# A change to a kernel

A Trainium2 kernel in Tile. Each change is traced through the code before it is run; then its result is given, and at the end why.

## The inputs

From the reference program:

~~~python
D_MODEL = 1024
BATCH = 1
SEQ = 256
DEPTH = 2
MEM_LEN = 256
HEAD_DIM = 64
SELF_WIDTH = 3 * D_MODEL // 4
N_MOBA_HEADS = SELF_WIDTH // HEAD_DIM
N_DIFF_HEADS = SELF_WIDTH // (2 * HEAD_DIM)
N_MEM_HEADS = 4
MEM_WIDTH = N_MEM_HEADS * HEAD_DIM
A_IN = 3 * SELF_WIDTH + MEM_WIDTH
B_IN = SELF_WIDTH + MEM_WIDTH
D_FF = 4 * D_MODEL
MOBA_BLOCK = 256
MOBA_TOPK = 3
Q_BLOCK = 128
MOBA_Q_CHUNK = 32
ROPE_THETA = 10000.0
EPS = 1e-6
NEG = -1e30
N_A_LAYERS = DEPTH // 2
N_B_LAYERS = DEPTH - N_A_LAYERS
kernel_name = "yoco_diffattn_moba_hybrid"
_drawn_inputs = setup_inputs
def setup_inputs(seed: int = 0) -> dict:
    key = jax.random.key(seed)
    ks = iter(jax.random.split(key, 40))
    def nrm(shape, scale):
        return jax.random.normal(next(ks), shape, jnp.float32) * scale
    def gain(shape):
        return 1.0 + nrm(shape, 0.02)
    NA, NBL, D = N_A_LAYERS, N_B_LAYERS, D_MODEL
    return {
        "x": nrm((BATCH, SEQ, D), 1.0),
        "mem": nrm((BATCH, MEM_LEN, D), 1.0),
        "a_norm_attn": gain((NA, D)),
        "a_w_in": nrm((NA, D, A_IN), D ** -0.5),
        "a_lambda": nrm((NA, 4, HEAD_DIM), 0.1),
        "a_subln": gain((NA, 2 * HEAD_DIM)),
        "a_mem_norm": gain((NA, D)),
        "a_w_mem_kv": nrm((NA, D, 2 * MEM_WIDTH), D ** -0.5),
        "a_w_out": nrm((NA, D, D), D ** -0.5),
        "a_norm_mlp": gain((NA, D)),
        "a_w_up": nrm((NA, D, D_FF), D ** -0.5),
        "a_w_down": nrm((NA, D_FF, D), D_FF ** -0.5),
        "kv_norm": gain((D,)),
        "w_kv": nrm((D, 2 * SELF_WIDTH), D ** -0.5),
        "b_norm_attn": gain((NBL, D)),
        "b_w_in": nrm((NBL, D, B_IN), D ** -0.5),
        "b_mem_norm": gain((NBL, D)),
        "b_w_mem_kv": nrm((NBL, D, 2 * MEM_WIDTH), D ** -0.5),
        "b_w_out": nrm((NBL, D, D), D ** -0.5),
        "b_norm_mlp": gain((NBL, D)),
        "b_w_up": nrm((NBL, D, D_FF), D ** -0.5),
        "b_w_down": nrm((NBL, D_FF, D), D_FF ** -0.5),
        "final_norm": gain((D,)),
    }
def setup_inputs(seed=0):
    import zlib
    import numpy as np
    out = dict(_drawn_inputs(seed))
    spreads = {}
    factors = {'a_lambda': 6.217,
     'a_subln': 3.739,
     'a_mem_norm': 8.0,
     'a_norm_mlp': 3.319,
     'kv_norm': 8.0,
     'b_norm_attn': 8.0,
     'b_mem_norm': 8.0,
     'b_norm_mlp': 13.358,
     'final_norm': 7.987}
    for name, (base, spread) in spreads.items():
        noise = np.random.default_rng([zlib.crc32(name.encode()), seed]).standard_normal(out[name].shape)
        drawn = base * np.exp(spread * noise) if base else spread * noise
        out[name] = __import__('jax').numpy.asarray(drawn.astype(out[name].dtype))
    for name, factor in factors.items():
        out[name] = (out[name] * factor).astype(out[name].dtype)
    return out
~~~

## The kernel

This version passes the check below.

~~~python
import math
from contextlib import ExitStack
import concourse.bass as bass
import concourse.tile as tile
from concourse import mybir
from concourse._compat import with_exitstack
F32 = mybir.dt.float32
F32R = mybir.dt.float32r
BF = mybir.dt.bfloat16
I32 = mybir.dt.int32
AF = mybir.ActivationFunctionType
OP = mybir.AluOpType
AX = mybir.AxisListType
D, S, FF = 1024, 256, 4096
KT = D // 128
EPS = 1e-6
LAM0 = 0.8 - 0.6 * math.exp(0.0)
GAINS = ("a_norm_attn", "a_mem_norm", "a_norm_mlp", "kv_norm", "b_norm_attn", "b_mem_norm",
         "b_norm_mlp", "final_norm")
NCHUNK = 192
CW = 1024
NW = 8
@with_exitstack
def tile_hybrid(ctx: ExitStack, tc: tile.TileContext, xt, memt, wall, gains, subln, lam, trig, out):
    nc = tc.nc
    const = ctx.enter_context(tc.tile_pool(name="const", bufs=1))
    wts = ctx.enter_context(tc.tile_pool(name="wts", bufs=1))
    work = ctx.enter_context(tc.tile_pool(name="work", bufs=1))
    psum = ctx.enter_context(tc.tile_pool(name="psum", bufs=1, space=bass.MemoryType.PSUM))
    pools = {}
    def acc(name):
        return psum.tile([128, 512], F32, name=name, tag="acc", bufs=4)
    def tps(name):
        return psum.tile([128, 512], F32, name=name, tag="tps", bufs=2)
    def sps(name):
        return psum.tile([128, 512], F32, name=name, tag="sps", bufs=2)
    def atile(shape, name, tag, bufs, dt=F32):
        return pools["a"].tile(shape, dt, name=name, tag=tag, bufs=bufs)
    state = {"i": 0}
    def chunk(pieces=1, dma_pieces=1):
        i = state["i"]
        state["i"] += 1
        w = wts.tile([128, CW], F32, name="w", tag="w", bufs=4)
        h = wts.tile([128, CW], F32R, name="wh", tag="wh", bufs=NW)
        l = wts.tile([128, CW], F32R, name="wl", tag="wl", bufs=NW)
        n = CW // dma_pieces
        for p in range(dma_pieces):
            nc.sync.dma_start(w[:, p * n:(p + 1) * n], wall[i][:, p * n:(p + 1) * n])
        n = CW // pieces
        for p in range(pieces):
            s = slice(p * n, (p + 1) * n)
            nc.scalar.copy(h[:, s], w[:, s])
            nc.vector.tensor_sub(l[:, s], w[:, s], h[:, s].bitcast(F32))
        return h, l
    def split_scaled(src, gain, h, l):
        nc.scalar.activation(h, src, AF.Copy, scale=gain)
        nc.vector.scalar_tensor_tensor(l, src, gain, h.bitcast(F32), op0=OP.mult, op1=OP.subtract)
    def split_pair(name, tag, pool):
        ts = [pool.tile([128, KT, S], F32R, name=name + c, tag=tag + c, bufs=1) for c in "hl"]
        return [[t[:, k] for k in range(KT)] for t in ts]
    def split_norm(src, gname, name, tag, pool):
        h, l = split_pair(name, tag, pool)
        for k in range(KT):
            split_scaled(src[:, k], g[gname][:, k:k + 1], h[k], l[k])
        return h, l
    def mem_split(gname, st, first=False):
        hs, ls = [], []
        for a in range(2):
            w = wts.tile([128, 4, S], F32, name="mw", tag="w", bufs=4)
            h = wts.tile([128, 4, S], F32R, name="mh", tag="wh", bufs=NW)
            l = wts.tile([128, 4, S], F32R, name="ml", tag="wl", bufs=NW)
            if first and a == 0:
                nc.sync.dma_start(w[:, 0:2], memt[:, 0:2])
                yield
                nc.sync.dma_start(w[:, 2:4], memt[:, 2:4])
            else:
                nc.sync.dma_start(w, memt[:, 4 * a:4 * a + 4])
            for i in range(4):
                k = 4 * a + i
                split_scaled(w[:, i], g[gname][:, k:k + 1], h[:, i], l[:, i])
                hs.append(h[:, i])
                ls.append(l[:, i])
            for i in range(4):
                if st is not None:
                    st.add(w[:, i])
            yield
        yield hs, ls
    def rsqrt(ms, n, name):
        y = work.tile([128, n], F32, name=name, tag="rs_y", bufs=8)
        t = work.tile([128, n], F32, name=name + "t", tag="rs_t", bufs=4)
        q = work.tile([128, n], F32, name=name + "q", tag="rs_q", bufs=4)
        nc.vector.tensor_scalar(y.bitcast(I32), ms.bitcast(I32), -0.5, float(0x5F3759DF), op0=OP.mult, op1=OP.add)
        nc.vector.tensor_mul(t, y, y)
        nc.vector.tensor_mul(t, t, ms)
        nc.vector.scalar_tensor_tensor(q, t, -10.0 / 3.0, t, op0=OP.add, op1=OP.mult)
        nc.vector.scalar_tensor_tensor(y, q, 5.0, y, op0=OP.add, op1=OP.mult)
        nc.vector.scalar_tensor_tensor(t, y, -0.5 * 0.375 ** 2, y, op0=OP.mult, op1=OP.mult)
        nc.vector.tensor_mul(t, t, ms)
        nc.vector.tensor_scalar(t, t, 0.375, 1.5 * 0.375, op0=OP.mult, op1=OP.add)
        nc.vector.tensor_mul(y, y, t)
        return y
    class Stats:
        def __init__(self, name, early=KT):
            self.name, self.n, self.early, self.ps = name, 0, early, None
            self.acc = work.tile([128, S], F32, name=name + "acc", tag="sqa", bufs=2)
        def add(self, src):
            self.n += 1
            if self.n == 1:
                nc.scalar.activation(self.acc, src, AF.Square)
                return
            sq = work.tile([128, S], F32, name="sq", tag="sq", bufs=3)
            nc.scalar.activation(sq, src, AF.Square)
            if self.n > self.early:
                self.mm(sq, False, self.n == KT)
                return
            nc.gpsimd.tensor_tensor(self.acc, self.acc, sq, op=OP.add)
            if self.n == self.early and self.early < KT:
                self.mm(self.acc, True, False)
        def mm(self, src, start, stop):
            if self.ps is None:
                self.ps = tps(self.name + "_ss")
            for h in range(2):
                nc.tensor.matmul(self.ps[:, h:h + 1], src[:, h * 128:(h + 1) * 128], ones[:, 0:1],
                                 start=start and h == 0, stop=stop, skip_group_check=True)
        def rstd(self, pool=None):
            if self.early == KT:
                self.mm(self.acc, True, True)
            ms = work.tile([128, 2], F32, name=self.name + "_ms", tag="ms", bufs=4)
            nc.vector.tensor_scalar(ms, self.ps[:, 0:2], 1.0 / D, EPS, op0=OP.mult, op1=OP.add)
            return rsqrt(ms, 2, self.name)
    def stats(src, name):
        st = Stats(name)
        for k in range(KT):
            st.add(src[:, k])
        return st.rstd()
    def bcast(col, name):
        ps = tps(name + "_bc")
        for h in range(2):
            dg = work.tile([128, 128], F32, name="dg", tag="dg", bufs=2)
            nc.vector.tensor_scalar_mul(dg, ident, col[:, h:h + 1])
            nc.tensor.matmul(ps[:, h * 128:(h + 1) * 128], ones, dg, start=True, stop=True)
        o = work.tile([128, S], F32, name=name, tag="bc", bufs=1)
        nc.vector.tensor_copy(o, ps[:, 0:S])
        return o
    def nat_block(parts, ch=None):
        if ch is None:
            ch = [chunk() for _ in range(4)]
        pss = [acc("nat"), acc("nat")]
        for xh, xl, c0, c1 in parts:
            for k in range(KT):
                wh, wl = ch[k // 2]
                o = (k % 2) * 512
                for hf in range(2):
                    ts = slice(hf * 128, (hf + 1) * 128)
                    for i, (a, b) in enumerate(((xh, wh), (xl, wh), (xh, wl))):
                        nc.tensor.matmul(pss[hf][:, c0:c1], a[k][:, ts], b[:, o + c0:o + c1],
                                         start=(k == 0 and i == 0), stop=(k == KT - 1 and i == 2))
        return pss
    def evac(ps, hf, r, name, tag, pool):
        v = pool.tile([128, 512], F32, name=name, tag=tag, bufs=1)
        nc.scalar.activation(v, ps, AF.Copy, scale=r[:, hf:hf + 1])
        return v
    def rope(ps, hf, r, name):
        z = atile([128, 8, 64], name, "rope", 4)
        t = atile([128, 8, 64], name + "t", "ropet", 1)
        pv = ps.rearrange("p (h e) -> p h e", h=8)
        c = r[:, hf:hf + 1]
        def b(a):
            return a[:, None, :].to_broadcast([128, 8, a.shape[-1]])
        cos, sin = trig_t[:, hf, 0], trig_t[:, hf, 1]
        nc.vector.scalar_tensor_tensor(z, pv, c, b(cos), op0=OP.mult, op1=OP.mult)
        nc.vector.scalar_tensor_tensor(t[:, :, 0:32], pv[:, :, 32:64], c, b(sin[:, 0:32]), op0=OP.mult, op1=OP.mult)
        nc.vector.scalar_tensor_tensor(t[:, :, 32:64], pv[:, :, 0:32], c, b(sin[:, 32:64]), op0=OP.mult, op1=OP.mult)
        nc.vector.tensor_add(z, z, t)
        return z.rearrange("p h e -> p (h e)")
    def scores(srcs, causal, name):
        ps = tps(name + "qkT")
        for i, s in enumerate(srcs):
            nc.tensor.transpose(ps[:, i * 128:(i + 1) * 128], s, ident)
        qk = atile([128, 512], name + "qk", "qk", 2)
        nc.scalar.copy(qk, ps)
        mx = work.tile([128, 2, 2], F32, name=name + "mx", tag="mx", bufs=4)
        ss = work.tile([128, 2, 2], F32, name=name + "ss", tag="ss", bufs=4)
        n0 = 128 if causal else 256
        p = []
        for hd in range(2):
            r = slice(hd * 64, hd * 64 + 64)
            ps = sps(name + "s")
            for qb, (off, n) in enumerate(((0, n0), (n0, 256))):
                nc.tensor.matmul(ps[:, off:off + n], qk[r, qb * 128:(qb + 1) * 128], qk[r, 256:256 + n],
                                 start=True, stop=not causal)
                if causal:
                    nc.tensor.matmul(ps[:, off + n - 128:off + n], ident_b, mask_b, start=False, stop=True)
            if causal:
                nc.vector.reduce_max(mx[:, 0, hd:hd + 1], ps[:, 0:128], axis=AX.X)
                nc.vector.reduce_max(mx[:, 1, hd:hd + 1], ps[:, 128:384], axis=AX.X)
            else:
                nc.vector.reduce_max(mx[:, :, hd], ps.rearrange("p (q n) -> p q n", q=2), axis=AX.X)
            nc.vector.tensor_scalar_mul(mx[:, :, hd], mx[:, :, hd], -0.125)
            pt = atile([128, 512], name + "p", "p", 4)
            for qb, (off, n) in enumerate(((0, n0), (n0, 256))):
                nc.scalar.activation(pt[:, off:off + n], ps[:, off:off + n], AF.Exp, scale=0.125,
                                     bias=mx[:, qb, hd:hd + 1], accum_out=ss[:, qb, hd:hd + 1])
            p.append(pt)
        rs = work.tile([128, 2, 2], F32, name=name + "rs", tag="rs", bufs=8)
        nc.vector.reciprocal(rs, ss)
        return p, rs
    def p_transpose(p, n, name, on_act):
        ps = tps(name + "_ps")
        for i in range(n):
            nc.tensor.transpose(ps[:, i * 128:(i + 1) * 128], p[:, i * 128:(i + 1) * 128], ident)
        o = atile([128, 128 * n], name, f"pT{n}", 8 if n == 3 else 2)
        if on_act:
            nc.scalar.copy(o, ps[:, :n * 128])
        else:
            nc.vector.tensor_copy(o, ps[:, :n * 128])
        return o
    def finish_o(o, kt, ohl, gain):
        oh, ol = ohl
        ps = tps("oT")
        for qb in range(2):
            nc.tensor.transpose(ps[:, qb * 128:(qb + 1) * 128], o[:, qb], ident)
        if gain is None:
            nc.scalar.copy(oh[kt], ps[:, 0:S])
            nc.vector.tensor_sub(ol[kt], ps[:, 0:S], oh[kt].bitcast(F32))
        else:
            split_scaled(ps[:, 0:S], gain, oh[kt], ol[kt])
    def plain_T(p, causal, name):
        return [p_transpose(p[hd], 3 if causal else 4, f"{name}T{hd}", hd) for hd in range(2)]
    def plain_out(pT, rs, v, vcol, causal, kt, ohl, name):
        ps = tps(name + "_o")
        for qb in range(2):
            for hd in range(2):
                o = ps[:, qb * 128 + hd * 64:qb * 128 + hd * 64 + 64]
                vc = slice(vcol + hd * 64, vcol + hd * 64 + 64)
                if causal:
                    blks = ((0, 0),) if qb == 0 else ((1, 0), (2, 1))
                else:
                    blks = ((2 * qb, 0), (2 * qb + 1, 1))
                for i, (b, kb) in enumerate(blks):
                    nc.tensor.matmul(o, pT[hd][:, b * 128:(b + 1) * 128], v[kb][:, vc],
                                     start=(i == 0), stop=(i == len(blks) - 1))
        o = atile([128, 2, 128], name, "o", 3)
        nc.vector.tensor_tensor(o.rearrange("p a (b e) -> p (a b) e", b=2),
                                ps[:, 0:256].rearrange("p (c e) -> p c e", c=4),
                                rs.rearrange("p a b -> p (a b)")[:, :, None].to_broadcast([128, 4, 64]), op=OP.mult)
        finish_o(o, kt, ohl, None)
    def diff_T(p, rs, name, on_act):
        sr = work.tile([128, 2], F32, name="sr", tag="sr", bufs=3)
        nc.vector.reciprocal(sr, rs[:, :, 0])
        nc.vector.tensor_mul(sr, rs[:, :, 1], sr)
        nc.vector.tensor_scalar_mul(sr, sr, nlam)
        for qb, c in enumerate((slice(0, 128), slice(128, 384))):
            nc.vector.scalar_tensor_tensor(p[0][:, c], p[1][:, c], sr[:, qb:qb + 1], p[0][:, c],
                                           op0=OP.mult, op1=OP.add)
        return p_transpose(p[0], 3, name + "T", on_act)
    def diff_out(wT, rs, v, vcol, kt, ohl, name):
        vc = slice(vcol, vcol + 128)
        ps = tps(name + "_o")
        nc.tensor.matmul(ps[:, 0:128], wT[:, 0:128], v[0][:, vc], start=True, stop=True)
        nc.tensor.matmul(ps[:, 128:256], wT[:, 128:256], v[0][:, vc], start=True, stop=False)
        nc.tensor.matmul(ps[:, 128:256], wT[:, 256:384], v[1][:, vc], start=False, stop=True)
        o = atile([128, 2, 128], name, "o", 3)
        nc.vector.tensor_tensor(o, ps[:, 0:256].rearrange("p (a e) -> p a e", a=2),
                                rs[:, :, 0:1].to_broadcast([128, 2, 128]), op=OP.mult)
        ms = work.tile([128, 2], F32, name=name + "ms", tag="msq", bufs=3)
        for qb in range(2):
            dump = work.tile([128, 128], F32, name="dump", tag="dump", bufs=2)
            nc.scalar.activation(dump, o[:, qb], AF.Square, accum_out=ms[:, qb:qb + 1])
        nc.vector.tensor_scalar(ms, ms, 1.0 / 128, EPS, op0=OP.mult, op1=OP.add)
        rr = rsqrt(ms, 2, "rr")
        nc.vector.tensor_tensor(o, o, rr[:, :, None].to_broadcast([128, 2, 128]), op=OP.mult)
        finish_o(o, kt, ohl, sub8)
    def out_proj(ohl, order, state):
        oh, ol = ohl
        if "ps" not in state:
            state["ps"] = [acc("op") for _ in range(4)]
            state["n"] = 0
        last = state["n"] + len(order) == KT
        ch = {k: chunk() for k in order}
        def one(k, m, first, stop):
            wh, wl = ch[k]
            ws = slice(m * 128, (m + 1) * 128)
            o = state["ps"][m // 2][:, (m % 2) * S:(m % 2 + 1) * S]
            for i, (a, b) in enumerate(((wh, oh), (wl, oh), (wh, ol))):
                nc.tensor.matmul(o, a[:, ws], b[k], start=(first and m % 2 == 0 and i == 0),
                                 stop=(stop and i == 2), skip_group_check=True)
        if not last:
            for k in order:
                for m in range(8):
                    one(k, m, state["n"] == 0, False)
                state["n"] += 1
            return
        for b in range(4):
            for k in order:
                for m in (2 * b, 2 * b + 1):
                    one(k, m, False, k == order[-1])
            ps = state["ps"][b]
            for m in (2 * b, 2 * b + 1):
                nc.vector.tensor_add(xT[:, m], xT[:, m], ps[:, (m % 2) * S:(m % 2 + 1) * S])
    def mlp(gname, name, done=None):
        with tc.tile_pool(name=name + "p", bufs=1) as pools["m"]:
            mlp_body(gname, name, done)
    def mlp_body(gname, name, done):
        xh, xl = split_norm(xT, gname, name, "xn", work)
        r = stats(xT, name)
        rb = bcast(r, name + "rb")
        uh, ul = [pools["m"].tile([128, 32, S], F32R, name="u" + c, tag="u" + c, bufs=1) for c in "hl"]
        for b in range(16):
            ps = acc("up")
            for mi in range(2):
                wh, wl = [t.rearrange("p (k c) -> p k c", k=8) for t in chunk()]
                for k in range(KT):
                    for i, (a, bb) in enumerate(((wh, xh), (wl, xh), (wh, xl))):
                        nc.tensor.matmul(ps[:, mi * S:(mi + 1) * S], a[:, k], bb[k],
                                         start=(k == 0 and i == 0), stop=(k == KT - 1 and i == 2))
            u = pools["m"].tile([128, 2, S], F32, name="u", tag="u", bufs=3)
            nc.vector.scalar_tensor_tensor(u, ps.rearrange("p (a s) -> p a s", a=2), 0.0,
                                           rb[:, None, :].to_broadcast([128, 2, S]), op0=OP.max, op1=OP.mult)
            nc.scalar.activation(u, u, AF.Square)
            nc.scalar.copy(uh[:, 2 * b:2 * b + 2], u)
            nc.vector.tensor_sub(ul[:, 2 * b:2 * b + 2], u, uh[:, 2 * b:2 * b + 2].bitcast(F32))
        for m in range(8):
            ps = acc("down")
            for c in range(4):
                wh, wl = [t.rearrange("p (k c) -> p k c", k=8) for t in chunk()]
                for kk in range(8):
                    k = c * 8 + kk
                    for i, (a, bb) in enumerate(((wh, uh), (wl, uh), (wh, ul))):
                        nc.tensor.matmul(ps[:, 0:S], a[:, kk], bb[:, k], start=(k == 0 and i == 0),
                                         stop=(k == 31 and i == 2))
            nc.vector.tensor_add(xT[:, m], xT[:, m], ps[:, 0:S])
            if done is not None:
                done(m)
    def mixer(name, diff, rx, qx, kx, mkv):
        ohl = split_pair("o" + name, "o", pools["a"])
        def qk_block():
            if qx is kx:
                pss = nat_block([qx + (0, 512)])
            else:
                pss = nat_block([qx + (0, 256), kx + (256, 512)])
            return [rope(pss[hf], hf, rx, f"z{name}{hf}") for hf in range(2)]
        def v_block(n):
            if qx is kx or n == 0:
                pss = nat_block([kx + (0, 512)])
            else:
                pss = nat_block([kx + (0, 256), qx + (256, 512)])
            return [evac(pss[hf], hf, rx, f"v{n}{hf}", f"v{n}{hf}", pools["a"]) for hf in range(2)]
        def first(z, pr):
            c = (pr % 2) * 128
            return scores([z[hf][:, o + c:o + c + 128] for o in (0, 256) for hf in range(2)], True, f"{name}{pr}")
        def turn(prs, pr):
            if diff:
                return diff_T(*prs, f"{name}o{pr}", pr % 2), prs[1]
            return plain_T(prs[0], True, f"{name}o{pr}"), prs[1]
        def second(prs, pr, v):
            (diff_out if diff else causal_out)(*prs, v, (pr % 4) * 128, pr, ohl, f"{name}o{pr}")
        def causal_out(pT, rs, v, vcol, kt, ohl, nm):
            plain_out(pT, rs, v, vcol, True, kt, ohl, nm)
        def mfirst(jm):
            c = 256 + jm * 128
            m = jm * 128
            srcs = [v1[0][:, c:c + 128], v1[1][:, c:c + 128], mkv[0][:, m:m + 128], mkv[1][:, m:m + 128]]
            return scores(srcs, False, f"{name}m{jm}")
        def msecond(prs, jm):
            pT = plain_T(prs[0], False, f"{name}mo{jm}")
            plain_out(pT, prs[1], mkv, 256 + jm * 128, False, 6 + jm, ohl, f"{name}mo{jm}")
        st = {}
        z = qk_block()
        s4 = first(z, 4)
        s5 = first(z, 5)
        v1 = v_block(1)
        s4 = turn(s4, 4)
        s5 = turn(s5, 5)
        second(s4, 4, v1)
        second(s5, 5, v1)
        m0 = mfirst(0)
        m1 = mfirst(1)
        z = qk_block()
        msecond(m0, 0)
        s0 = first(z, 0)
        msecond(m1, 1)
        s1 = first(z, 1)
        z = qk_block()
        s0 = turn(s0, 0)
        s2 = first(z, 2)
        s1 = turn(s1, 1)
        s3 = first(z, 3)
        s2 = turn(s2, 2)
        s3 = turn(s3, 3)
        v0 = v_block(0)
        for pr, sc in enumerate((s0, s1, s2, s3)):
            second(sc, pr, v0)
        out_proj(ohl, (4, 5, 6, 7), st)
        out_proj(ohl, (0, 1, 2, 3), st)
    NG = len(GAINS)
    xT = const.tile([128, KT, S], F32, name="xT")
    g_all = const.tile([128, NG, KT], F32, name="g_all")
    g = {n: g_all[:, i] for i, n in enumerate(GAINS)}
    nc.sync.dma_start(g_all, gains)
    jp = const.tile([128, 128], I32, name="jp")
    nc.gpsimd.iota(jp, pattern=[[1, 128]], base=0, channel_multiplier=-1)
    ident = const.tile([128, 128], F32, name="ident")
    nc.vector.tensor_scalar(ident, jp, 0.0, None, op0=OP.is_equal)
    ident_b = const.tile([128, 128], BF, name="ident_b")
    nc.vector.tensor_scalar(ident_b, jp, 0.0, None, op0=OP.is_equal)
    mask_b = const.tile([128, 128], BF, name="mask_b")
    nc.vector.tensor_scalar(mask_b, jp, 0.0, -1e30, op0=OP.is_gt, op1=OP.mult)
    ones = const.tile([128, 128], F32, name="ones")
    nc.vector.memset(ones, 1.0)
    trig_t = const.tile([128, 2, 2, 64], F32, name="trig_t")
    sub8 = const.tile([128, 1], F32, name="sub8")
    lam_t = const.tile([128, 4, 64], F32, name="lam_t")
    nlam = const.tile([128, 1], F32, name="nlam")
    mr = const.tile([128, 2], F32, name="mr")
    def mem_evac(pss, name):
        return [evac(pss[hf], hf, mr, f"mkv{hf}", f"mkv{hf}", pools["a"]) for hf in range(2)]
    with tc.tile_pool(name="attnA", bufs=1) as pools["a"]:
        mst = Stats("mr")
        steps = mem_split("a_mem_norm", mst, True)
        next(steps)
        ch = [chunk(2, 2)]
        next(steps)
        ch += [chunk(2)]
        next(steps)
        ch += [chunk(), chunk()]
        mh, ml = next(steps)
        nc.sync.dma_start(xT[:, 0:4], xt[:, 0:4])
        nc.sync.dma_start(xT[:, 4:8], xt[:, 4:8])
        pss = nat_block([(mh, ml, 0, 512)], ch)
        nc.vector.tensor_copy(mr, mst.rstd())
        mkv = mem_evac(pss, "a")
        xa = tuple(split_norm(xT, "a_norm_attn", "xa", "xn", work))
        nc.sync.dma_start(trig_t, trig)
        nc.sync.dma_start(sub8, subln)
        nc.sync.dma_start(lam_t, bass.AP(tensor=lam.tensor, offset=lam.offset, ap=[[0, 128], [64, 4], [1, 64]]))
        ra = stats(xT, "ra")
        nc.vector.tensor_scalar_mul(sub8, sub8, 1.0 - LAM0)
        lt = work.tile([128, 2, 64], F32, name="lt")
        lv = lam_t.rearrange("p (a b) e -> p a b e", b=2)
        nc.vector.tensor_mul(lt, lv[:, :, 0], lv[:, :, 1])
        ls = work.tile([128, 2], F32, name="ls")
        nc.vector.reduce_sum(ls, lt, axis=AX.X)
        le = work.tile([128, 2], F32, name="le")
        nc.scalar.activation(le, ls, AF.Exp)
        nc.vector.tensor_sub(nlam, le[:, 1:2], le[:, 0:1])
        nc.vector.tensor_scalar_add(nlam, nlam, -LAM0)
        mixer("a", True, ra, xa, xa, mkv)
    mlp("a_norm_mlp", "ma")
    with tc.tile_pool(name="attnB", bufs=1) as pools["a"]:
        *_, (mh, ml) = mem_split("b_mem_norm", None)
        mkv = mem_evac(nat_block([(mh, ml, 0, 512)]), "b")
        kn = tuple(split_norm(xT, "kv_norm", "xk", "xn", work))
        qn = tuple(split_norm(xT, "b_norm_attn", "xq", "xq", pools["a"]))
        rx = stats(xT, "rx")
        mixer("b", False, rx, qn, kn, mkv)
    fin = {}
    def final_tile(k):
        if k == 0:
            fin["st"] = Stats("rf", KT - 1)
            fin["ps"] = [sps("fin"), acc("fin"), sps("fin"), acc("fin")]
        fin["st"].add(xT[:, k])
        xg = work.tile([128, S], F32, name="xg", tag="xg", bufs=2)
        nc.scalar.activation(xg, xT[:, k], AF.Copy, scale=g["final_norm"][:, k:k + 1])
        for hf in range(2):
            nc.tensor.transpose(fin["ps"][hf * 2 + k // 4][:, (k % 4) * 128:(k % 4 + 1) * 128],
                                xg[:, hf * 128:(hf + 1) * 128], ident)
    mlp("b_norm_mlp", "mb", final_tile)
    r = fin["st"].rstd()
    tail = ctx.enter_context(tc.tile_pool(name="tail", bufs=1))
    for i in range(4):
        hf, c = divmod(i, 2)
        y = tail.tile([128, 512], F32, name="y", tag="y", bufs=4)
        if c:
            nc.vector.tensor_scalar_mul(y, fin["ps"][i], r[:, hf:hf + 1])
        else:
            nc.scalar.activation(y, fin["ps"][i], AF.Copy, scale=r[:, hf:hf + 1])
        nc.sync.dma_start(out[hf, :, c * 512:(c + 1) * 512], y)
def _layout(inp):
    import numpy as np
    def tok(a):
        return a.reshape(S, KT, 128).transpose(2, 1, 0)
    def nat(w):
        n = w.shape[1] // 512
        return w.reshape(4, 2, 128, n, 512).transpose(3, 0, 2, 1, 4).reshape(n * 4, 128, CW)
    def outp(w):
        return w.reshape(8, 128, CW)[[4, 5, 6, 7, 0, 1, 2, 3]]
    def up(w):
        return w.reshape(KT, 128, 32, 128).transpose(2, 1, 0, 3).reshape(32, 128, CW)
    def down(w):
        return w.reshape(4, 8, 128, 8, 128).transpose(3, 0, 2, 1, 4).reshape(32, 128, CW)
    def mix(q, k, v, qm):
        qk = [np.concatenate([q[:, j * 256:(j + 1) * 256], k[:, j * 256:(j + 1) * 256]], axis=1) for j in range(3)]
        return nat(np.concatenate([qk[2], v[:, 512:], qm, qk[0], qk[1], v[:, :512]], axis=1))
    aw, bw, kv = inp["a_w_in"][0], inp["b_w_in"][0], inp["w_kv"]
    wall = np.concatenate([
        nat(inp["a_w_mem_kv"][0]), mix(aw[:, :768], aw[:, 768:1536], aw[:, 1536:2304], aw[:, 2304:]), outp(inp["a_w_out"][0]),
        up(inp["a_w_up"][0]), down(inp["a_w_down"][0]),
        nat(inp["b_w_mem_kv"][0]), mix(bw[:, :768], kv[:, :768], kv[:, 768:], bw[:, 768:]), outp(inp["b_w_out"][0]), up(inp["b_w_up"][0]), down(inp["b_w_down"][0])], axis=0)
    assert wall.shape == (NCHUNK, 128, CW)
    gains = np.stack([inp[n].reshape(KT, 128) for n in GAINS], axis=0).transpose(2, 0, 1)
    half = 32
    inv = (np.float32(1.0) / (np.float32(10000.0) ** (np.arange(half, dtype=np.float32) / np.float32(half))))
    ang = np.arange(S, dtype=np.float32)[:, None] * inv.astype(np.float32)[None, :]
    c, s = np.cos(ang).astype(np.float32), np.sin(ang).astype(np.float32)
    trig = np.stack([np.concatenate([c, c], 1), np.concatenate([-s, s], 1)], axis=1)
    trig = trig.reshape(2, 128, 2, 64).transpose(1, 0, 2, 3)
    return {
        "xt": tok(inp["x"]), "memt": tok(inp["mem"]), "wall": wall, "gains": gains,
        "subln": inp["a_subln"].reshape(128, 1), "lam": inp["a_lambda"].reshape(4, 64), "trig": trig,
    }
def kernel(**inputs):
    import numpy as np
    import concourse.bacc as bacc
    from concourse.bass_utils import run_bass_kernel_spmd
    inp = {k: np.asarray(v) for k, v in inputs.items()}
    arrays = {k: np.ascontiguousarray(v) for k, v in _layout(inp).items()}
    nc = bacc.Bacc("TRN2", target_bir_lowering=False, num_devices=1)
    args = [nc.dram_tensor(k, a.shape, mybir.dt.from_np(a.dtype), kind="ExternalInput").ap()
            for k, a in arrays.items()]
    out = nc.dram_tensor("out", (2, 128, D), F32, kind="ExternalOutput").ap()
    with tile.TileContext(nc, schedule_with_timeline_sim=True) as tc:
        tile_hybrid(tc, *args, out)
    r = run_bass_kernel_spmd(nc, [arrays], core_ids=[0])
    return np.asarray(r.results[0]["out"]).reshape(1, S, D)
~~~

## The check

Each version is built for the chip and then run in the instruction-level simulator with its race detector on. The run must end, and the outputs must be finite and agree with the reference within bounds. A version can fail by a data race, a semaphore race, a deadlock, NaN or inf, wrong values, a read of memory that it has not written, or a refusal by the build. The simulator fills memory that was never written with NaN and refuses most reads of bytes that still belong to an earlier tile. Tile gives a tile its slot at its first write; tiles of one tag take their slots in the order in which the code first writes them, while other ready work may be reordered; a deadlock over slots is found when the kernel is built.

## Change 1, to the kernel above

~~~diff
--- before.py
+++ after.py
@@ -161,16 +161,16 @@
         nc.scalar.activation(v, ps, AF.Copy, scale=r[:, hf:hf + 1])
         return v
     def rope(ps, hf, r, name):
+        zs = atile([128, 8, 64], name + "s", "ropes", 2)
         z = atile([128, 8, 64], name, "rope", 4)
         t = atile([128, 8, 64], name + "t", "ropet", 1)
-        pv = ps.rearrange("p (h e) -> p h e", h=8)
-        c = r[:, hf:hf + 1]
+        nc.scalar.activation(zs, ps.rearrange("p (h e) -> p h e", h=8), AF.Copy, scale=r[:, hf:hf + 1])
         def b(a):
             return a[:, None, :].to_broadcast([128, 8, a.shape[-1]])
         cos, sin = trig_t[:, hf, 0], trig_t[:, hf, 1]
-        nc.vector.scalar_tensor_tensor(z, pv, c, b(cos), op0=OP.mult, op1=OP.mult)
-        nc.vector.scalar_tensor_tensor(t[:, :, 0:32], pv[:, :, 32:64], c, b(sin[:, 0:32]), op0=OP.mult, op1=OP.mult)
-        nc.vector.scalar_tensor_tensor(t[:, :, 32:64], pv[:, :, 0:32], c, b(sin[:, 32:64]), op0=OP.mult, op1=OP.mult)
+        for o in (0, 32):
+            nc.gpsimd.tensor_tensor(t[:, :, o:o + 32], zs[:, :, 32 - o:64 - o], b(sin[:, o:o + 32]), op=OP.mult)
+        nc.vector.tensor_tensor(z, zs, b(cos), op=OP.mult)
         nc.vector.tensor_add(z, z, t)
         return z.rearrange("p h e -> p (h e)")
     def scores(srcs, causal, name):
@@ -227,7 +227,7 @@
             split_scaled(ps[:, 0:S], gain, oh[kt], ol[kt])
     def plain_T(p, causal, name):
         return [p_transpose(p[hd], 3 if causal else 4, f"{name}T{hd}", hd) for hd in range(2)]
-    def plain_out(pT, rs, v, vcol, causal, kt, ohl, name):
+    def plain_out(pT, rs, v, vcol, causal, name):
         ps = tps(name + "_o")
         for qb in range(2):
             for hd in range(2):
@@ -240,11 +240,11 @@
                 for i, (b, kb) in enumerate(blks):
                     nc.tensor.matmul(o, pT[hd][:, b * 128:(b + 1) * 128], v[kb][:, vc],
                                      start=(i == 0), stop=(i == len(blks) - 1))
-        o = atile([128, 2, 128], name, "o", 3)
+        o = atile([128, 2, 128], name, "o", 4)
         nc.vector.tensor_tensor(o.rearrange("p a (b e) -> p (a b) e", b=2),
                                 ps[:, 0:256].rearrange("p (c e) -> p c e", c=4),
                                 rs.rearrange("p a b -> p (a b)")[:, :, None].to_broadcast([128, 4, 64]), op=OP.mult)
-        finish_o(o, kt, ohl, None)
+        return o
     def diff_T(p, rs, name, on_act):
         sr = work.tile([128, 2], F32, name="sr", tag="sr", bufs=3)
         nc.vector.reciprocal(sr, rs[:, :, 0])
@@ -254,23 +254,30 @@
             nc.vector.scalar_tensor_tensor(p[0][:, c], p[1][:, c], sr[:, qb:qb + 1], p[0][:, c],
                                            op0=OP.mult, op1=OP.add)
         return p_transpose(p[0], 3, name + "T", on_act)
-    def diff_out(wT, rs, v, vcol, kt, ohl, name):
-        vc = slice(vcol, vcol + 128)
-        ps = tps(name + "_o")
-        nc.tensor.matmul(ps[:, 0:128], wT[:, 0:128], v[0][:, vc], start=True, stop=True)
-        nc.tensor.matmul(ps[:, 128:256], wT[:, 128:256], v[0][:, vc], start=True, stop=False)
-        nc.tensor.matmul(ps[:, 128:256], wT[:, 256:384], v[1][:, vc], start=False, stop=True)
-        o = atile([128, 2, 128], name, "o", 3)
-        nc.vector.tensor_tensor(o, ps[:, 0:256].rearrange("p (a e) -> p a e", a=2),
-                                rs[:, :, 0:1].to_broadcast([128, 2, 128]), op=OP.mult)
-        ms = work.tile([128, 2], F32, name=name + "ms", tag="msq", bufs=3)
-        for qb in range(2):
-            dump = work.tile([128, 128], F32, name="dump", tag="dump", bufs=2)
-            nc.scalar.activation(dump, o[:, qb], AF.Square, accum_out=ms[:, qb:qb + 1])
+    def diff_out(prs, prl, v, name):
+        os_ = []
+        n = len(prl)
+        ms = work.tile([128, n, 2], F32, name=name + "ms", tag="msq", bufs=2)
+        for j, pr in enumerate(prl):
+            wT, rs = prs[j]
+            vc = slice((pr % 4) * 128, (pr % 4) * 128 + 128)
+            ps = tps(name + "_o")
+            nc.tensor.matmul(ps[:, 0:128], wT[:, 0:128], v[0][:, vc], start=True, stop=True)
+            nc.tensor.matmul(ps[:, 128:256], wT[:, 128:256], v[0][:, vc], start=True, stop=False)
+            nc.tensor.matmul(ps[:, 128:256], wT[:, 256:384], v[1][:, vc], start=False, stop=True)
+            o = atile([128, 2, 128], name, "o", 4)
+            for qb in range(2):
+                nc.scalar.activation(o[:, qb], ps[:, qb * 128:(qb + 1) * 128], AF.Copy, scale=rs[:, qb, 0:1])
+            for qb in range(2):
+                dump = work.tile([128, 128], F32, name="dump", tag="dump", bufs=2)
+                nc.scalar.activation(dump, o[:, qb], AF.Square, accum_out=ms[:, j, qb:qb + 1])
+            os_.append(o)
         nc.vector.tensor_scalar(ms, ms, 1.0 / 128, EPS, op0=OP.mult, op1=OP.add)
-        rr = rsqrt(ms, 2, "rr")
-        nc.vector.tensor_tensor(o, o, rr[:, :, None].to_broadcast([128, 2, 128]), op=OP.mult)
-        finish_o(o, kt, ohl, sub8)
+        rr = rsqrt(ms.rearrange("p a b -> p (a b)"), 2 * n, name + "rr")
+        for j in range(n):
+            nc.gpsimd.tensor_tensor(os_[j], os_[j], rr[:, 2 * j:2 * j + 2, None].to_broadcast([128, 2, 128]),
+                                    op=OP.mult)
+        return os_
     def out_proj(ohl, order, state):
         oh, ol = ohl
         if "ps" not in state:
@@ -332,67 +339,82 @@
             nc.vector.tensor_add(xT[:, m], xT[:, m], ps[:, 0:S])
             if done is not None:
                 done(m)
-    def mixer(name, diff, rx, qx, kx, mkv):
+    def mixer(name, diff, rx, qx, kx, mem_kv, first_ch=None):
         ohl = split_pair("o" + name, "o", pools["a"])
-        def qk_block():
+        def qk_block(ch=None):
             if qx is kx:
-                pss = nat_block([qx + (0, 512)])
+                pss = nat_block([qx + (0, 512)], ch)
             else:
-                pss = nat_block([qx + (0, 256), kx + (256, 512)])
-            return [rope(pss[hf], hf, rx, f"z{name}{hf}") for hf in range(2)]
+                pss = nat_block([qx + (0, 256), kx + (256, 512)], ch)
+            return [rope(pss[hf], hf, rx(), f"z{name}{hf}") for hf in range(2)]
         def v_block(n):
             if qx is kx or n == 0:
                 pss = nat_block([kx + (0, 512)])
             else:
                 pss = nat_block([kx + (0, 256), qx + (256, 512)])
-            return [evac(pss[hf], hf, rx, f"v{n}{hf}", f"v{n}{hf}", pools["a"]) for hf in range(2)]
+            return [evac(pss[hf], hf, rx(), f"v{n}{hf}", f"v{n}{hf}", pools["a"]) for hf in range(2)]
         def first(z, pr):
             c = (pr % 2) * 128
             return scores([z[hf][:, o + c:o + c + 128] for o in (0, 256) for hf in range(2)], True, f"{name}{pr}")
         def turn(prs, pr):
             if diff:
-                return diff_T(*prs, f"{name}o{pr}", pr % 2), prs[1]
+                return diff_T(*prs, f"{name}o{pr}", True), prs[1]
             return plain_T(prs[0], True, f"{name}o{pr}"), prs[1]
-        def second(prs, pr, v):
-            (diff_out if diff else causal_out)(*prs, v, (pr % 4) * 128, pr, ohl, f"{name}o{pr}")
-        def causal_out(pT, rs, v, vcol, kt, ohl, nm):
-            plain_out(pT, rs, v, vcol, True, kt, ohl, nm)
+        def second(prs, prl, v):
+            if diff:
+                return diff_out(prs, prl, v, f"{name}o{prl[0]}")
+            return [plain_out(*x, v, (pr % 4) * 128, True, f"{name}o{pr}") for x, pr in zip(prs, prl)]
+        def third(os_, prl):
+            for o, pr in zip(os_, prl):
+                finish_o(o, pr, ohl, sub8 if diff and pr < 6 else None)
         def mfirst(jm):
             c = 256 + jm * 128
             m = jm * 128
             srcs = [v1[0][:, c:c + 128], v1[1][:, c:c + 128], mkv[0][:, m:m + 128], mkv[1][:, m:m + 128]]
             return scores(srcs, False, f"{name}m{jm}")
+        def mturn(prs, jm):
+            return plain_T(prs[0], False, f"{name}mo{jm}"), prs[1]
         def msecond(prs, jm):
-            pT = plain_T(prs[0], False, f"{name}mo{jm}")
-            plain_out(pT, prs[1], mkv, 256 + jm * 128, False, 6 + jm, ohl, f"{name}mo{jm}")
+            return plain_out(*prs, mkv, 256 + jm * 128, False, f"{name}mo{jm}")
         st = {}
+        if not diff:
+            mkv = mem_kv()
+        z = qk_block(first_ch)
+        p4 = first(z, 4)
+        p5 = first(z, 5)
         z = qk_block()
-        s4 = first(z, 4)
-        s5 = first(z, 5)
+        t4 = turn(p4, 4)
+        p0 = first(z, 0)
+        t5 = turn(p5, 5)
+        p1 = first(z, 1)
         v1 = v_block(1)
-        s4 = turn(s4, 4)
-        s5 = turn(s5, 5)
-        second(s4, 4, v1)
-        second(s5, 5, v1)
+        o45 = second((t4, t5), (4, 5), v1)
+        t0 = turn(p0, 0)
+        t1 = turn(p1, 1)
+        z = qk_block()
+        third(o45, (4, 5))
+        p2 = first(z, 2)
+        p3 = first(z, 3)
+        if diff:
+            mkv = mem_kv()
         m0 = mfirst(0)
+        t2 = turn(p2, 2)
         m1 = mfirst(1)
-        z = qk_block()
-        msecond(m0, 0)
-        s0 = first(z, 0)
-        msecond(m1, 1)
-        s1 = first(z, 1)
-        z = qk_block()
-        s0 = turn(s0, 0)
-        s2 = first(z, 2)
-        s1 = turn(s1, 1)
-        s3 = first(z, 3)
-        s2 = turn(s2, 2)
-        s3 = turn(s3, 3)
+        t3 = turn(p3, 3)
         v0 = v_block(0)
-        for pr, sc in enumerate((s0, s1, s2, s3)):
-            second(sc, pr, v0)
-        out_proj(ohl, (4, 5, 6, 7), st)
-        out_proj(ohl, (0, 1, 2, 3), st)
+        m0 = mturn(m0, 0)
+        o01 = second((t0, t1), (0, 1), v0)
+        m1 = mturn(m1, 1)
+        mo0 = msecond(m0, 0)
+        o23 = second((t2, t3), (2, 3), v0)
+        third(o01, (0, 1))
+        mo1 = msecond(m1, 1)
+        third((mo0,), (6,))
+        out_proj(ohl, (4, 5), st)
+        third(o23, (2, 3))
+        third((mo1,), (7,))
+        out_proj(ohl, (0, 1), st)
+        out_proj(ohl, (2, 3, 6, 7), st)
     NG = len(GAINS)
     xT = const.tile([128, KT, S], F32, name="xT")
     g_all = const.tile([128, NG, KT], F32, name="g_all")
@@ -416,21 +438,16 @@
     def mem_evac(pss, name):
         return [evac(pss[hf], hf, mr, f"mkv{hf}", f"mkv{hf}", pools["a"]) for hf in range(2)]
     with tc.tile_pool(name="attnA", bufs=1) as pools["a"]:
-        mst = Stats("mr")
-        steps = mem_split("a_mem_norm", mst, True)
-        next(steps)
-        ch = [chunk(2, 2)]
-        next(steps)
-        ch += [chunk(2)]
-        next(steps)
-        ch += [chunk(), chunk()]
-        mh, ml = next(steps)
-        nc.sync.dma_start(xT[:, 0:4], xt[:, 0:4])
-        nc.sync.dma_start(xT[:, 4:8], xt[:, 4:8])
-        pss = nat_block([(mh, ml, 0, 512)], ch)
-        nc.vector.tensor_copy(mr, mst.rstd())
-        mkv = mem_evac(pss, "a")
-        xa = tuple(split_norm(xT, "a_norm_attn", "xa", "xn", work))
+        xh, xl = split_pair("xa", "xn", work)
+        first_ch = []
+        for k in range(KT):
+            if k in (0, 1, 2, 4):
+                n = max(k, 1)
+                nc.sync.dma_start(xT[:, k:k + n], xt[:, k:k + n])
+            if k in (0, 2, 4, 6):
+                first_ch.append(chunk(2, 2 if k == 0 else 1))
+            split_scaled(xT[:, k], g["a_norm_attn"][:, k:k + 1], xh[k], xl[k])
+        xa = (xh, xl)
         nc.sync.dma_start(trig_t, trig)
         nc.sync.dma_start(sub8, subln)
         nc.sync.dma_start(lam_t, bass.AP(tensor=lam.tensor, offset=lam.offset, ap=[[0, 128], [64, 4], [1, 64]]))
@@ -445,15 +462,27 @@
         nc.scalar.activation(le, ls, AF.Exp)
         nc.vector.tensor_sub(nlam, le[:, 1:2], le[:, 0:1])
         nc.vector.tensor_scalar_add(nlam, nlam, -LAM0)
-        mixer("a", True, ra, xa, xa, mkv)
+        def mem_a():
+            mst = Stats("mr")
+            *_, (mh, ml) = mem_split("a_mem_norm", mst)
+            pss = nat_block([(mh, ml, 0, 512)])
+            nc.vector.tensor_copy(mr, mst.rstd())
+            return mem_evac(pss, "a")
+        mixer("a", True, lambda: ra, xa, xa, mem_a, first_ch)
     mlp("a_norm_mlp", "ma")
     with tc.tile_pool(name="attnB", bufs=1) as pools["a"]:
-        *_, (mh, ml) = mem_split("b_mem_norm", None)
-        mkv = mem_evac(nat_block([(mh, ml, 0, 512)]), "b")
+        rb_ = {}
+        def mem_b():
+            *_, (mh, ml) = mem_split("b_mem_norm", None)
+            r = mem_evac(nat_block([(mh, ml, 0, 512)]), "b")
+            return r
+        def rx():
+            if "r" not in rb_:
+                rb_["r"] = stats(xT, "rx")
+            return rb_["r"]
         kn = tuple(split_norm(xT, "kv_norm", "xk", "xn", work))
         qn = tuple(split_norm(xT, "b_norm_attn", "xq", "xq", pools["a"]))
-        rx = stats(xT, "rx")
-        mixer("b", False, rx, qn, kn, mkv)
+        mixer("b", False, rx, qn, kn, mem_b)
     fin = {}
     def final_tile(k):
         if k == 0:
@@ -484,7 +513,7 @@
         n = w.shape[1] // 512
         return w.reshape(4, 2, 128, n, 512).transpose(3, 0, 2, 1, 4).reshape(n * 4, 128, CW)
     def outp(w):
-        return w.reshape(8, 128, CW)[[4, 5, 6, 7, 0, 1, 2, 3]]
+        return w.reshape(8, 128, CW)[[4, 5, 0, 1, 2, 3, 6, 7]]
     def up(w):
         return w.reshape(KT, 128, 32, 128).transpose(2, 1, 0, 3).reshape(32, 128, CW)
     def down(w):
@@ -492,11 +521,17 @@
     def mix(q, k, v, qm):
         qk = [np.concatenate([q[:, j * 256:(j + 1) * 256], k[:, j * 256:(j + 1) * 256]], axis=1) for j in range(3)]
         return nat(np.concatenate([qk[2], v[:, 512:], qm, qk[0], qk[1], v[:, :512]], axis=1))
+    def mix(q, k, v, qm, mem, first):
+        qk = [np.concatenate([q[:, j * 256:(j + 1) * 256], k[:, j * 256:(j + 1) * 256]], axis=1) for j in range(3)]
+        b = [qk[2], qk[0], v[:, 512:], qm, qk[1], v[:, :512]]
+        b.insert(0 if first else 5, mem)
+        return nat(np.concatenate(b, axis=1))
     aw, bw, kv = inp["a_w_in"][0], inp["b_w_in"][0], inp["w_kv"]
     wall = np.concatenate([
-        nat(inp["a_w_mem_kv"][0]), mix(aw[:, :768], aw[:, 768:1536], aw[:, 1536:2304], aw[:, 2304:]), outp(inp["a_w_out"][0]),
-        up(inp["a_w_up"][0]), down(inp["a_w_down"][0]),
-        nat(inp["b_w_mem_kv"][0]), mix(bw[:, :768], kv[:, :768], kv[:, 768:], bw[:, 768:]), outp(inp["b_w_out"][0]), up(inp["b_w_up"][0]), down(inp["b_w_down"][0])], axis=0)
+        mix(aw[:, :768], aw[:, 768:1536], aw[:, 1536:2304], aw[:, 2304:], inp["a_w_mem_kv"][0], False),
+        outp(inp["a_w_out"][0]), up(inp["a_w_up"][0]), down(inp["a_w_down"][0]),
+        mix(bw[:, :768], kv[:, :768], kv[:, 768:], bw[:, 768:], inp["b_w_mem_kv"][0], True),
+        outp(inp["b_w_out"][0]), up(inp["b_w_up"][0]), down(inp["b_w_down"][0])], axis=0)
     assert wall.shape == (NCHUNK, 128, CW)
     gains = np.stack([inp[n].reshape(KT, 128) for n in GAINS], axis=0).transpose(2, 0, 1)
     half = 32
~~~

### Trace

1. The hunks, in order.
- `rope`: new tile `zs`, tag `ropes`, 2 slots of 2048 B. ScalarE evacuates PSUM, GpSimd forms `t`, VectorE forms `z`.
- `plain_out`: returns `o` instead of calling `finish_o`; tag `o` goes from 3 to 4 slots.
- `diff_out`: handles a list of pairs, with one `ms` of `[128, n, 2]` and one `rsqrt`; the final multiply moves to GpSimd.
- `mixer`: new order of blocks, `third`, `mturn`, lazy `mem_kv` and `rx()`, and three `out_proj` calls.
- Setup A: `xT` is loaded first, with `first_ch` interleaved and `mem_a` deferred.
- Setup B: `mem_b` and a lazy `rx`.
- `_layout`: `outp` row order, and `mix` with `mem` inserted.

2. `rope` operands. `zs` is SBUF, so the two GpSimd `tensor_tensor` calls read `zs` and `trig_t` and write `t`, never PSUM, which GpSimd cannot reach. With o=0 the source is columns 32:64 and with o=32 it is 0:32, matching the old halves; shapes are [128,8,32] on all three. `z` covers all 64 columns. The values are unchanged up to rounding.

3. Do weight chunks match the code order? For A, `b.insert(5, mem)` gives qk2, qk0, v[512:]+qm, qk1, mem, v[:512]. The mixer consumes `first_ch`, qk0, `v_block(1)`, qk1, `mem_kv()`, `v_block(0)`: equal. For B, mem is at index 0 and `if not diff: mkv = mem_kv()` runs first: equal. Each mix is 24 chunks; with 8+32+32 that is 96 per layer and 192 in all, matching `NCHUNK`.

4. `out_proj`. Rows [4,5,0,1,2,3,6,7] match calls (4,5), (0,1), (2,3,6,7). `state["n"]` runs 0, 2, 4, and 4+4 equals KT only in the third call. Start flags are set only for k=4, at even m. Each kt has its `third` before its use. This is consistent.

5. `mr` in B is the const tile written in `mem_a`; its writer precedes. `rx()` emits stats at the first `rope`, before its own read. In `diff_out`, `ms.rearrange` gives [128,4] and `rr[:, 2j:2j+2]` picks pair j. `o` has four slots: o45 takes two, o01 the next two, mo0 and o23 reuse o45's after `third(o45)`, and mo1 (written fourth after o01) needs an o01 slot, whose `third(o01, ...)` is written before it. No problem there.

6. Tag `p`, 4 slots, two per `scores`. p4, p5 fill it; t4 precedes p0, t5 precedes p1, t0 and t1 precede p2 and p3. Then `m0 = mfirst(0)` is written before `t2 = turn(p2, 2)`, with p2 and p3 holding all four. Can t2 run while m0's `Exp` lacks a slot? m0's `qkT` bank in `tps` is emptied by `nc.scalar.copy(qk, ps)`, needing only a `qk` slot that p2 frees. So t2 can get a `tps` bank and a `pT3` slot (8), it depends on nothing of m0's `p`, and its transposes free p2. Likewise m1 and t3: m1's `qkT` empties without a `p` slot. Ready work passes the blocked one, so this place makes progress.

7. Tag `pT4`: `f"pT{n}", 8 if n == 3 else 2`, unchanged, so 2 slots. The memory heads use n=4 and write two such tiles per `mturn`. Code order near the end is:
`m0 = mturn(m0, 0)`, `o01 = second(...)`, `m1 = mturn(m1, 1)`, `mo0 = msecond(m0, 0)`.
The first `mturn` takes both `pT4` slots. Their last readers are the matmuls in `msecond(m0, 0)`. The second `mturn` wants two more slots before that call.

8. Can reordering help, as in step 6? `p_transpose` takes `ps = tps(...)`, transposes into it, then copies it to `o`. Tag `tps` has 2 slots.
- m1 head 0: transposes into a `tps` bank; its copy needs a `pT4` slot, both held by m0. The bank stays held.
- m1 head 1: transposes into the other `tps` bank; its copy needs a `pT4` slot too. That bank stays held.
- `msecond(m0, 0)` begins with `ps = tps(name + "_o")`, the next `tps` tile in code order. Both banks are held, and it may not be written ahead of the two m1 tiles of its tag.
So the copies wait for `pT4`, `pT4` waits for mo0's matmuls, and those wait for a `tps` bank held by the copies.

9. Does another place break the ring? The o01 banks come earlier in the tag and are emptied by ScalarE copies into `o`, so m1 does get both banks. No other reader frees m0's `pT4`; the old code had each `msecond` do its transposes and matmuls together, so m0's tiles were freed before m1's. The cycle closes in layer A and would again in B.

10. Space in attnB, in bytes, counting small tiles as 32. const 12640, wts 81920, work 28512: 123072. The pool: `oh`/`ol` 16384, `xq` 16384, ropes 4096, rope 8192, ropet 2048, qk 4096, p 8192, pT3 12288, pT4 4096, o 4096, v 8192, mkv 4096: 92160. Total 215232. The Trainium skill's SBUF page gives 224 KiB less 16 KiB scratch, about 208 KiB or 212992, so this is 2240 over; the old total was about 210112. A space refusal is therefore a second fault. attnB opens only after attnA and the MLP, and addresses are assigned in the scheduling stage, so the ring in attnA would be met earlier if pools are placed in schedule order. If all pools were checked while tracing, the refusal would come first; the printed lines do not settle that.

11. Weighing: the slot ring over `pT4` and `tps` follows from counts 2 and 2 on every schedule that keeps tag order, and stands in the first mixer. The overflow belongs to the later pool and rests on an approximate limit. The forecast is a deadlock found at build, with a space refusal as the alternative.

Verdict before the run: it deadlocks (chance of passing: 4 in 100).

### Result

The version was refused by the build.

~~~text
ValueError: Not enough space for pool "attnB" with 90 kb per partition, max_allocated=0 in MemoryType.SB. There was 87.65625 kb per partition left
  Pool allocated at kernel.py:473
  line 558, in kernel: tile_hybrid(tc, *args, out)
~~~

## Trying a fix

Step 10 found this: its 92160 bytes are the message's 90 kb for `attnB`; 87.65625 kb is 89760, so 2400 are missing. Removing `ropes` recovers 4096; one slot recovers only 2048. Steps 7 to 9's ring over `pT4` and `tps` remains, and needs `msecond(m0, 0)` before m1's `mturn`.

~~~diff
--- before.py
+++ after.py
@@ -162,14 +162,13 @@
         return v
     def rope(ps, hf, r, name):
-        zs = atile([128, 8, 64], name + "s", "ropes", 2)
         z = atile([128, 8, 64], name, "rope", 4)
         t = atile([128, 8, 64], name + "t", "ropet", 1)
-        nc.scalar.activation(zs, ps.rearrange("p (h e) -> p h e", h=8), AF.Copy, scale=r[:, hf:hf + 1])
+        nc.scalar.activation(z, ps.rearrange("p (h e) -> p h e", h=8), AF.Copy, scale=r[:, hf:hf + 1])
         def b(a):
             return a[:, None, :].to_broadcast([128, 8, a.shape[-1]])
         cos, sin = trig_t[:, hf, 0], trig_t[:, hf, 1]
         for o in (0, 32):
-            nc.gpsimd.tensor_tensor(t[:, :, o:o + 32], zs[:, :, 32 - o:64 - o], b(sin[:, o:o + 32]), op=OP.mult)
-        nc.vector.tensor_tensor(z, zs, b(cos), op=OP.mult)
+            nc.gpsimd.tensor_tensor(t[:, :, o:o + 32], z[:, :, 32 - o:64 - o], b(sin[:, o:o + 32]), op=OP.mult)
+        nc.vector.tensor_tensor(z, z, b(cos), op=OP.mult)
         nc.vector.tensor_add(z, z, t)
         return z.rearrange("p h e -> p (h e)")
@@ -405,6 +404,6 @@
         m0 = mturn(m0, 0)
         o01 = second((t0, t1), (0, 1), v0)
+        mo0 = msecond(m0, 0)
         m1 = mturn(m1, 1)
-        mo0 = msecond(m0, 0)
         o23 = second((t2, t3), (2, 3), v0)
         third(o01, (0, 1))
~~~

The pool falls to 88064 bytes, 86 kb, under the 87.65625 kb left. Tile holds the in-place cosine multiply until GpSimd has read `z`, so values stay. m0's `pT4` tiles are now read before m1 wants them. The tight places left are the `p` slots around `mfirst` and the fourth `o` slot: o3 waits for o0, but one `tps` bank stays free for o0's transposes. A stall hidden there is the main risk. Chance of passing: 84 in 100.

The patched version passed the check.

The run confirms that `attnB` fits and that the patched order builds and gives right values; it was not on a chip. It cures the overflow and keeps GpSimd's share of `rope`. It gives up an overlap: the cosine multiply must now wait for GpSimd's reads of `z`. The swap was not tested alone, so the ring is not proven. Tag `o`'s fourth slot is no place to save 1024 B in this order: with three slots, o23's first tile would wait for o0's slot and its second for o1's, and each would hold a `tps` bank while `third(o01, (0, 1))`, which frees those slots, needs one.

## Why change 1 failed

A pool must fit beside the pools still open, here `const`, `wts` and `work`; the message sets the pool's size against the space left. Before the change the pool had neither the 4096 B of `ropes` nor the fourth `o` slot's 1024 B, so it needed 87040 B, or 85 kb. `attnA` escapes because the 16384 B of `xq` exist only in `attnB`.

On a chip. The build refuses this version, so no program exists and nothing reaches a chip.

The trace in hindsight. Step 10 found the real fault and its pool total is exact; step 11 ranked it second. Its shortage of 2240 B is 160 B below the true 2400 B; it rests on the page's approximate limit, and the message does not say where those bytes go.

The error was the order of events. Step 10 left open whether the pool is placed at scheduling or checked while tracing, and step 11 ranked the ring in `attnA` first. The code has `tile_hybrid(tc, *args, out)` inside `with tile.TileContext(...) as tc:`. Scheduling happens when that context exits, and the traceback stands in the `tile_hybrid` call, before the exit. An overflow of a pool opened there precedes any search for a slot deadlock, in whichever mixer the deadlock lies.

Steps 7 to 9's ring over `pT4` and `tps` was never reached by a run. The patched version does not have it: `mo0 = msecond(m0, 0)` now precedes `m1 = mturn(m1, 1)`, so its `tps` tile and matmuls come before m1's transposes.

Step 5 miscounted tag `o`. mo0 and o23 are three tiles, and o45 frees only two slots, so o23's second tile needs a slot of o01, whose `third(o01, (0, 1))` is written after it. This is no fault: o23's second tile holds one `tps` bank while it waits, and the other is free for that `third`. The patched version keeps `o23` before that `third` and passes.

To carry over. When a change makes a pool larger, by a new tag, more slots or a larger tile, add up that pool with every pool still open. Rank an overflow found while the kernel body is traced ahead of a slot deadlock, which is found only at scheduling.
